# Neighbourhood attention on the sample tokens: scores issued two groups ahead of values, with a shared helper that chains matmul issue order

A Trainium2 kernel in Tile, reviewed for correctness before it was run.

## The reference

~~~python
import math
import jax, jax.numpy as jnp
from jax import lax
import numpy as np
D_MODEL = 1024
BATCH = 1
SEQ = 128
DEPTH = 2
DEC_BATCH = 1
DEC_SEQ = 512
PAST_LEN = 128
GRID_W = 64
D_MIX = D_MODEL
LRU_W = D_MIX // 2
LRU_BLOCKS = 8
LRU_BW = LRU_W // LRU_BLOCKS
LRU_CONV = 4
LRU_C = 8.0
NA_HEADS = 4
NA_HD = 64
NA_W = NA_HEADS * NA_HD
NA_ROWS = 8
NA_COLS = 16
DF_HEADS = 4
DF_HD = 32
DF_VD = 2 * DF_HD
DF_QK_W = DF_HEADS * 2 * DF_HD
DF_V_W = DF_HEADS * DF_VD
D_IN = 2 * LRU_W + 3 * NA_W + 2 * DF_QK_W + DF_V_W
D_CAT = LRU_W + NA_W + DF_V_W
D_FF = 2816
FFN_CONV = 3
QBLOCK = 128
ROPE_BASE = 10000.0
EPS = 1e-6
NEG_INF = -1e30
N_MOD = 6
kernel_name = "hybrid_diffusion_prefix_trunk_step"
def rms_norm(x, g):
    xf = x.astype(jnp.float32)
    y = xf * lax.rsqrt(jnp.mean(xf * xf, axis=-1, keepdims=True) + EPS)
    return (y * g.astype(jnp.float32)).astype(x.dtype)
def modulate(x, shift, scale):
    return x * (1 + scale) + shift
def dwconv_centred(x, w, b):
    k = w.shape[0]
    left = (k - 1) // 2
    y = lax.conv_general_dilated(x, w[:, None, :].astype(x.dtype), window_strides=(1,),
                                 padding=[(left, k - 1 - left)],
                                 dimension_numbers=('NWC', 'WIO', 'NWC'),
                                 feature_group_count=x.shape[-1])
    return y + b.astype(x.dtype)
def in_projection(h, w_in):
    z = h @ w_in
    sizes = (LRU_W, LRU_W, NA_W, NA_W, NA_W, DF_QK_W, DF_QK_W, DF_V_W)
    offs = [int(o) for o in np.cumsum(sizes)[:-1]]
    return jnp.split(z, offs, axis=-1)
def merge_heads(y):
    b, hh, t, d = y.shape
    return y.transpose(0, 2, 1, 3).reshape(b, t, hh * d)
def rglru_coeffs(x, wa, ba, wx, bx, lam):
    b, t, w = x.shape
    xf = x.astype(jnp.float32)
    xb = xf.reshape(b, t, LRU_BLOCKS, LRU_BW)
    r = jax.nn.sigmoid(jnp.einsum('btni,nij->btnj', xb, wa.astype(jnp.float32)).reshape(b, t, w) + ba.astype(jnp.float32))
    i = jax.nn.sigmoid(jnp.einsum('btni,nij->btnj', xb, wx.astype(jnp.float32)).reshape(b, t, w) + bx.astype(jnp.float32))
    log_a = -LRU_C * r * jax.nn.softplus(-lam.astype(jnp.float32))
    a = jnp.exp(log_a)
    return a, jnp.sqrt(-jnp.expm1(2.0 * log_a)) * (i * xf)
def linear_scan(a, b, h0, reverse):
    end = -1 if reverse else 0
    b = b.at[:, end].add(a[:, end] * h0.astype(jnp.float32))
    def combine(e1, e2):
        a1, b1 = e1
        a2, b2 = e2
        return a1 * a2, a2 * b1 + b2
    _, h = lax.associative_scan(combine, (a, b), reverse=reverse, axis=1)
    return h
def lru_bidir(x, gate, p, h0f, h0b):
    af, bf = rglru_coeffs(x, p['lru_wa'][0], p['lru_ba'][0], p['lru_wx'][0], p['lru_bx'][0], p['lru_lambda'][0])
    hf = linear_scan(af, bf, h0f, False)
    ab, bb = rglru_coeffs(x, p['lru_wa'][1], p['lru_ba'][1], p['lru_wx'][1], p['lru_bx'][1], p['lru_lambda'][1])
    hb = linear_scan(ab, bb, h0b, True)
    y = ((hf + hb) * jax.nn.gelu(gate.astype(jnp.float32))).astype(x.dtype)
    return y, hf[:, -1], hb[:, 0]
def blocked_attention(q, k, v):
    nq, d = q.shape[-2], q.shape[-1]
    nb = nq // QBLOCK
    qb = jnp.moveaxis(q.reshape(q.shape[:-2] + (nb, QBLOCK, d)), -3, 0)
    kt = jnp.swapaxes(k, -1, -2)
    def one_block(qi):
        s = jnp.matmul(qi, kt).astype(jnp.float32)
        return jnp.matmul(jax.nn.softmax(s, axis=-1).astype(v.dtype), v)
    o = jnp.moveaxis(lax.map(one_block, qb), 0, -3)
    return o.reshape(o.shape[:-3] + (nq, o.shape[-1]))
def rope_axis(x, pos):
    half = x.shape[-1] // 2
    freqs = ROPE_BASE ** (-jnp.arange(half, dtype=jnp.float32) / half)
    ang = pos[:, None].astype(jnp.float32) * freqs[None, :]
    cos, sin = jnp.cos(ang).astype(x.dtype), jnp.sin(ang).astype(x.dtype)
    x1, x2 = x[..., :half], x[..., half:]
    return jnp.concatenate([x1 * cos - x2 * sin, x2 * cos + x1 * sin], axis=-1)
def rope_2d(x):
    t = jnp.arange(x.shape[-2])
    n = x.shape[-1] // 2
    return jnp.concatenate([rope_axis(x[..., :n], t // GRID_W), rope_axis(x[..., n:], t % GRID_W)], axis=-1)
def na_qkv(q, k, v, p):
    b, t, _ = q.shape
    q = rms_norm(q.reshape(b, t, NA_HEADS, NA_HD), p['na_q_norm']) * (NA_HD ** -0.5)
    k = rms_norm(k.reshape(b, t, NA_HEADS, NA_HD), p['na_k_norm'])
    v = v.reshape(b, t, NA_HEADS, NA_HD)
    return q.transpose(0, 2, 1, 3), k.transpose(0, 2, 1, 3), v.transpose(0, 2, 1, 3)
def df_qkv(q, k, v, p):
    b, t, _ = q.shape
    q = rms_norm(q.reshape(b, t, DF_HEADS, 2, DF_HD), p['df_q_norm']).transpose(0, 2, 3, 1, 4)
    k = rms_norm(k.reshape(b, t, DF_HEADS, 2, DF_HD), p['df_k_norm']).transpose(0, 2, 3, 1, 4)
    v = v.reshape(b, t, DF_HEADS, DF_VD).transpose(0, 2, 1, 3)
    return q, k, v
def diff_combine(o, p, lam_init):
    lv = p['df_lambda'].astype(jnp.float32)
    lam = jnp.exp(jnp.sum(lv[0] * lv[1])) - jnp.exp(jnp.sum(lv[2] * lv[3])) + lam_init
    y = o[:, :, 0] - lam.astype(o.dtype) * o[:, :, 1]
    return rms_norm(y, p['df_subln']) * (1.0 - lam_init)
def neighbourhood_attention(q, k, v, ck, cv, rpb):
    b, hh, t, d = q.shape
    rows_n = t // GRID_W
    kr = min(NA_ROWS, rows_n)
    ncb = GRID_W // NA_COLS
    kbw = 2 * NA_COLS
    rows = jnp.arange(rows_n)
    row_idx = jnp.clip(rows - kr // 2, 0, rows_n - kr)[:, None] + jnp.arange(kr)[None, :]
    cb = jnp.arange(ncb)
    col_idx = jnp.clip(cb * NA_COLS - NA_COLS // 2, 0, GRID_W - kbw)[:, None] + jnp.arange(kbw)[None, :]
    qcol = cb[:, None] * NA_COLS + jnp.arange(NA_COLS)[None, :]
    cstart = jnp.clip(qcol - NA_COLS // 2, 0, GRID_W - NA_COLS)
    kc = col_idx[:, None, :]
    in_win = (kc >= cstart[:, :, None]) & (kc < cstart[:, :, None] + NA_COLS)
    d_col = jnp.clip(kc - qcol[:, :, None] + NA_COLS - 1, 0, 2 * NA_COLS - 2)
    d_row = row_idx - rows[:, None] + NA_ROWS - 1
    bias = rpb[:, d_row[:, None, None, :, None], d_col[None, :, :, None, :]]
    qg = q.reshape(b, hh, rows_n, ncb, NA_COLS, d)
    gi_r, gi_c = row_idx[:, :, None, None], col_idx[None, None, :, :]
    kg = k.reshape(b, hh, rows_n, GRID_W, d)[:, :, gi_r, gi_c]
    vg = v.reshape(b, hh, rows_n, GRID_W, d)[:, :, gi_r, gi_c]
    s_loc = jnp.einsum('bhrcqd,bhrkcwd->bhrcqkw', qg, kg).astype(jnp.float32) + bias.astype(jnp.float32)
    s_loc = jnp.where(in_win[:, :, None, :], s_loc, NEG_INF)
    s_ctx = jnp.einsum('bhrcqd,bhld->bhrcql', qg, ck).astype(jnp.float32)
    n_loc = kr * kbw
    s = jnp.concatenate([s_loc.reshape(b, hh, rows_n, ncb, NA_COLS, n_loc), s_ctx], axis=-1)
    pr = jax.nn.softmax(s, axis=-1).astype(v.dtype)
    p_loc = pr[..., :n_loc].reshape(b, hh, rows_n, ncb, NA_COLS, kr, kbw)
    out = (jnp.einsum('bhrcqkw,bhrkcwd->bhrcqd', p_loc, vg)
           + jnp.einsum('bhrcql,bhld->bhrcqd', pr[..., n_loc:], cv))
    return out.reshape(b, hh, t, d)
def context_mixer(h, p, lam_init):
    b = h.shape[0]
    lx, lg, nq, nk, nv, dq, dk, dv = in_projection(h, p['w_in'])
    zeros = jnp.zeros((b, LRU_W), jnp.float32)
    ya, sf, sb = lru_bidir(dwconv_centred(lx, p['lru_conv_w'], p['lru_conv_b']), lg, p, zeros, zeros)
    q, k, v = na_qkv(nq, nk, nv, p)
    yb = blocked_attention(q, k, v)
    q2, k2, v2 = df_qkv(dq, dk, dv, p)
    o = blocked_attention(q2 * (DF_HD ** -0.5), k2, v2[:, :, None])
    yc = diff_combine(o, p, lam_init)
    y = jnp.concatenate([ya, merge_heads(yb), merge_heads(yc)], axis=-1) @ p['w_out']
    return y, (jnp.stack([sf, sb], axis=1), k, v, k2, v2)
def latent_mixer(h, st, ck, cv, dck, dcv, p, lam_init):
    lx, lg, nq, nk, nv, dq, dk, dv = in_projection(h, p['w_in'])
    ya, _, _ = lru_bidir(dwconv_centred(lx, p['lru_conv_w'], p['lru_conv_b']), lg, p, st[:, 0], st[:, 1])
    q, k, v = na_qkv(nq, nk, nv, p)
    yb = neighbourhood_attention(q, k, v, ck, cv, p['na_rpb'])
    q2, k2, v2 = df_qkv(dq, dk, dv, p)
    q2 = rope_2d(q2) * (DF_HD ** -0.5)
    keys = jnp.concatenate([rope_2d(k2), dck.astype(k2.dtype)], axis=-2)
    vals = jnp.concatenate([v2, dcv.astype(v2.dtype)], axis=-2)[:, :, None]
    yc = diff_combine(blocked_attention(q2, keys, vals), p, lam_init)
    y = jnp.concatenate([ya, merge_heads(yb), merge_heads(yc)], axis=-1) @ p['w_out']
    return y, None
def conv_ffn(h, p):
    u = dwconv_centred(h @ p['ffn_up'], p['ffn_conv_w'], p['ffn_conv_b'])
    val, gate = jnp.split(u, 2, axis=-1)
    return (jax.nn.gelu(gate) * val) @ p['ffn_down']
def trunk_layer(x, mod, mixer_fn, p):
    sh_a, sc_a, g_a, sh_f, sc_f, g_f = jnp.split(mod, N_MOD, axis=-1)
    y, extra = mixer_fn(modulate(rms_norm(x, p['norm_mix']), sh_a, sc_a))
    x = x + g_a * y
    x = x + g_f * conv_ffn(modulate(rms_norm(x, p['norm_ffn']), sh_f, sc_f), p)
    return x, extra
def setup_inputs(seed: int = 0) -> dict:
    key = jax.random.key(seed)
    ks = iter(jax.random.split(key, 40))
    def nrm(shape, s):
        return jax.random.normal(next(ks), shape, jnp.float32) * s
    u = jax.random.uniform(next(ks), (DEPTH, 2, LRU_W), jnp.float32, 0.9, 0.999)
    sa = u ** (1.0 / LRU_C)
    return {
        "x_prompt": nrm((BATCH, SEQ, D_MODEL), 1.0),
        "x_sample": nrm((DEC_BATCH, DEC_SEQ, D_MODEL), 1.0),
        "state_lru": nrm((DEC_BATCH, DEPTH, 2, LRU_W), 0.5),
        "cache_na_k": nrm((DEC_BATCH, DEPTH, NA_HEADS, PAST_LEN, NA_HD), 1.0),
        "cache_na_v": nrm((DEC_BATCH, DEPTH, NA_HEADS, PAST_LEN, NA_HD), 1.0),
        "cache_df_k": nrm((DEC_BATCH, DEPTH, DF_HEADS, 2, PAST_LEN, DF_HD), 1.0),
        "cache_df_v": nrm((DEC_BATCH, DEPTH, DF_HEADS, PAST_LEN, DF_VD), 1.0),
        "c": nrm((DEC_BATCH, D_MODEL), 1.0),
        "c_ctx": nrm((D_MODEL,), 1.0),
        "ada_w": nrm((DEPTH, D_MODEL, N_MOD * D_MODEL), D_MODEL ** -0.5),
        "ada_b": nrm((DEPTH, N_MOD * D_MODEL), 0.02),
        "norm_mix": 1.0 + nrm((DEPTH, D_MODEL), 0.05),
        "norm_ffn": 1.0 + nrm((DEPTH, D_MODEL), 0.05),
        "w_in": nrm((DEPTH, D_MODEL, D_IN), D_MODEL ** -0.5),
        "lru_conv_w": nrm((DEPTH, LRU_CONV, LRU_W), LRU_CONV ** -0.5),
        "lru_conv_b": nrm((DEPTH, LRU_W), 0.01),
        "lru_wa": nrm((DEPTH, 2, LRU_BLOCKS, LRU_BW, LRU_BW), LRU_BW ** -0.5),
        "lru_ba": nrm((DEPTH, 2, LRU_W), 0.01),
        "lru_wx": nrm((DEPTH, 2, LRU_BLOCKS, LRU_BW, LRU_BW), LRU_BW ** -0.5),
        "lru_bx": nrm((DEPTH, 2, LRU_W), 0.01),
        "lru_lambda": jnp.log(sa) - jnp.log1p(-sa),
        "na_q_norm": 1.0 + nrm((DEPTH, NA_HD), 0.05),
        "na_k_norm": 1.0 + nrm((DEPTH, NA_HD), 0.05),
        "na_rpb": nrm((DEPTH, NA_HEADS, 2 * NA_ROWS - 1, 2 * NA_COLS - 1), 0.1),
        "df_q_norm": 1.0 + nrm((DEPTH, DF_HD), 0.05),
        "df_k_norm": 1.0 + nrm((DEPTH, DF_HD), 0.05),
        "df_lambda": nrm((DEPTH, 4, DF_HD), 0.1),
        "df_subln": 1.0 + nrm((DEPTH, DF_VD), 0.05),
        "w_out": nrm((DEPTH, D_CAT, D_MODEL), D_CAT ** -0.5),
        "ffn_up": nrm((DEPTH, D_MODEL, 2 * D_FF), D_MODEL ** -0.5),
        "ffn_conv_w": nrm((DEPTH, FFN_CONV, 2 * D_FF), FFN_CONV ** -0.5),
        "ffn_conv_b": nrm((DEPTH, 2 * D_FF), 0.01),
        "ffn_down": nrm((DEPTH, D_FF, D_MODEL), D_FF ** -0.5),
    }
def reference(x_prompt, x_sample, state_lru, cache_na_k, cache_na_v, cache_df_k, cache_df_v, c, c_ctx,
              ada_w, ada_b, norm_mix, norm_ffn, w_in, lru_conv_w, lru_conv_b, lru_wa, lru_ba, lru_wx, lru_bx,
              lru_lambda, na_q_norm, na_k_norm, na_rpb, df_q_norm, df_k_norm, df_lambda, df_subln, w_out,
              ffn_up, ffn_conv_w, ffn_conv_b, ffn_down):
    y_p = x_prompt
    y_s = x_sample
    s_lru, s_nk, s_nv, s_dk, s_dv = [], [], [], [], []
    for l in range(DEPTH):
        p = dict(w_in=w_in[l], lru_conv_w=lru_conv_w[l], lru_conv_b=lru_conv_b[l], lru_wa=lru_wa[l],
                 lru_ba=lru_ba[l], lru_wx=lru_wx[l], lru_bx=lru_bx[l], lru_lambda=lru_lambda[l],
                 na_q_norm=na_q_norm[l], na_k_norm=na_k_norm[l], na_rpb=na_rpb[l], df_q_norm=df_q_norm[l],
                 df_k_norm=df_k_norm[l], df_lambda=df_lambda[l], df_subln=df_subln[l], w_out=w_out[l],
                 norm_mix=norm_mix[l], norm_ffn=norm_ffn[l], ffn_up=ffn_up[l], ffn_conv_w=ffn_conv_w[l],
                 ffn_conv_b=ffn_conv_b[l], ffn_down=ffn_down[l])
        lam_init = 0.8 - 0.6 * math.exp(-0.3 * l)
        mod_ctx = (jax.nn.silu(c_ctx) @ ada_w[l] + ada_b[l])[None, None, :]
        y_p, (st, nk, nv, dk, dv) = trunk_layer(y_p, mod_ctx, lambda h: context_mixer(h, p, lam_init), p)
        s_lru.append(st)
        s_nk.append(nk)
        s_nv.append(nv)
        s_dk.append(dk)
        s_dv.append(dv)
        mod_lat = (jax.nn.silu(c) @ ada_w[l] + ada_b[l])[:, None, :]
        y_s, _ = trunk_layer(y_s, mod_lat,
                             lambda h: latent_mixer(h, state_lru[:, l], cache_na_k[:, l], cache_na_v[:, l],
                                                    cache_df_k[:, l], cache_df_v[:, l], p, lam_init), p)
    new_state_lru = jnp.stack(s_lru, axis=1)
    new_na_k = jnp.stack(s_nk, axis=1)
    new_na_v = jnp.stack(s_nv, axis=1)
    new_df_k = jnp.stack(s_dk, axis=1)
    new_df_v = jnp.stack(s_dv, axis=1)
    return (y_p, y_s, new_state_lru, new_na_k, new_na_v, new_df_k, new_df_v)
_drawn_inputs = setup_inputs
def setup_inputs(seed=0):
    import zlib
    import numpy as np
    out = dict(_drawn_inputs(seed))
    spreads = {}
    factors = {'cache_na_k': 4.847,
     'cache_na_v': 3.09,
     'cache_df_k': 5.432,
     'cache_df_v': 4.328,
     'lru_ba': 30.063,
     'lru_bx': 8.0,
     'na_q_norm': 8.0,
     'na_rpb': 8.0,
     'df_q_norm': 8.0,
     'df_lambda': 8.0,
     'df_subln': 5.886,
     'ffn_conv_b': 8.0}
    for name, (base, spread) in spreads.items():
        noise = np.random.default_rng([zlib.crc32(name.encode()), seed]).standard_normal(out[name].shape)
        drawn = base * np.exp(spread * noise) if base else spread * noise
        out[name] = __import__('jax').numpy.asarray(drawn.astype(out[name].dtype))
    for name, factor in factors.items():
        out[name] = (out[name] * factor).astype(out[name].dtype)
    return out
~~~

## The kernel before

This version passed the check below.

Parts that the change does not touch are left out, as marked.

~~~python
import math
from contextlib import ExitStack, contextmanager, nullcontext
import numpy as np
import concourse.bass as bass
import concourse.tile as tile
from concourse import mybir
from concourse._compat import with_exitstack
F32 = mybir.dt.float32
FR = mybir.dt.float32r
I32 = mybir.dt.int32
AF = mybir.ActivationFunctionType
OP = mybir.AluOpType
AX = mybir.AxisListType
P = 128
D = 1024
KD = D // P
TP = 128
TS = 512
T = TP + TS
NT = T // P
HALF = ((0, 320), (320, 640), (0, 256), (256, 640))
SEG = ((0, 128, 1), (128, 640, 0))
HSEG = [[(max(a, lo), min(b, hi), s) for a, b, s in SEG if max(a, lo) < min(b, hi)] for lo, hi in HALF]
DEPTH = 2
D_IN = 2560
FF = 2816
EPS = 1e-6
NEG = -1e30
V_ADAB, V_NMIX, V_NFFN, V_CW, V_CB, V_BA, V_BX, V_LAM, V_ST = 0, 48, 56, 64, 80, 84, 92, 100, 108
V_SUB, V_GQ, V_GK, V_R1 = 116, 117, 118, 119
V_W0, V_W1, V_W2, V_FB, V_N = 119, 163, 207, 251, 295
C_COS, C_SIN, C_MASK, C_N = 0, 128, 256, 352
KOFF = (0, 8, 24, 32)
KTYPE = (0, 1, 1, 2)
def shape_constants():
# ... lines 36 to 38 left out
    for a, pos in enumerate((t // 64, t % 64)):
        ang = (pos[:, None].astype(np.float32) * freqs[None, :]).astype(np.float64)
        cos, sin = np.cos(ang).astype(np.float32), np.sin(ang).astype(np.float32)
        for i in range(4):
            s = slice(i * P, i * P + P)
            o = i * 32 + a * 16
            c[:, C_COS + o:C_COS + o + 8] = cos[s]
# ... lines 46 to 48 left out
    col = 15 - np.arange(P) % 16
    for ty, (q0, k0) in enumerate(((0, 0), (16, 8), (48, 32))):
        start = np.clip(q0 + col - 8, 0, 48)[:, None]
        kc = (k0 + np.arange(32))[None, :]
        c[:, C_MASK + ty * 32:C_MASK + ty * 32 + 32] = np.where((kc >= start) & (kc < start + 16), 0.0, NEG)
    return c
def dram(ap, off, dims):
    return bass.AP(tensor=ap.tensor, offset=ap.offset + off, ap=[list(d) for d in dims])
@with_exitstack
def trunk_kernel(ctx: ExitStack, tc: tile.TileContext, A, O):
    nc = tc.nc
    PS = bass.MemoryType.PSUM
    const = ctx.enter_context(tc.tile_pool(name="const", bufs=1))
    tiny = ctx.enter_context(tc.tile_pool(name="tiny", bufs=4))
    gen = ctx.enter_context(tc.tile_pool(name="gen", bufs=8))
    rawp = ctx.enter_context(tc.tile_pool(name="rawp", bufs=2))
    ring = ctx.enter_context(tc.tile_pool(name="ring", bufs=4))
    hpool = ctx.enter_context(tc.tile_pool(name="hpool", bufs=1))
    xpool = ctx.enter_context(tc.tile_pool(name="xpool", bufs=1))
    scratch = ctx.enter_context(tc.tile_pool(name="scratch", bufs=1, space=bass.MemoryType.DRAM))
    ps_m = ctx.enter_context(tc.tile_pool(name="ps_m", bufs=3, space=PS))
    ps_s = ctx.enter_context(tc.tile_pool(name="ps_s", bufs=2, space=PS))
    ps_t = ctx.enter_context(tc.tile_pool(name="ps_t", bufs=2, space=PS))
    ps_a = ctx.enter_context(tc.tile_pool(name="ps_a", bufs=1, space=PS))
    def g_tile(w=T, dt=F32, name="g"):
        t = gen.tile([P, T], dt, tag="g", name=name)
        return t if w == T else t[:, :w]
    def pT_tile(w):
        return gen.tile([P, T], F32, tag="pT", name="pT", bufs=2)[:, :w]
    def raw_tile(name="raw"):
        return rawp.tile([P, 2048], F32, tag="raw", name=name)
    def m_tile():
        return ps_m.tile([P, 512], F32, tag="m", name="m")
    def o_tile():
        return ps_a.tile([P, 512], F32, tag="ada", name="o")
    def t_tile():
        return ps_t.tile([P, 512], F32, tag="t", name="t")
    def s_tile():
        return ps_s.tile([P, 512], F32, tag="s", name="s")
    def copy(eng, out, in_):
# ... lines 89 to 92 left out
        else:
            nc.gpsimd.tensor_copy(out, in_)
    def sub(out, a, b, eng=None):
        (eng or nc.vector).tensor_tensor(out, a, b, op=OP.subtract)
    def rsqrt(v, n, name="rs"):
        yi = tiny.tile([P, max(n, 3)], I32, tag=f"yi{max(n, 3)}", name=name, bufs=2)[:, :n]
        nc.vector.tensor_scalar(yi, v.bitcast(I32), -0.5, float(0x5F3759DF), op0=OP.mult, op1=OP.add)
        y = yi.bitcast(F32)
        w = tiny.tile([P, max(n, 3)], F32, tag=f"yw{max(n, 3)}", name=name + "w", bufs=2)[:, :n]
# ... lines 102 to 106 left out
    ident = const.tile([P, P], F32, name="ident")
    nc.sync.dma_start(ident, A["ident"])
    identr = const.tile([P, P], FR, name="identr")
    nc.vector.tensor_copy(identr, ident)
    ones = const.tile([P, P], F32, name="ones")
    nc.vector.memset(ones, 1.0)
    vec = [const.tile([P, V_N], F32, name=f"vec{l}") for l in range(DEPTH)]
    cT = const.tile([P, KD, 32], F32, name="cT")
    mod = [const.tile([P, 48, 2], F32, name=f"mod{l}") for l in range(DEPTH)]
    scl = [const.tile([P, 2, KD, 2], F32, name=f"scl{l}") for l in range(DEPTH)]
    csp = const.tile([P, 2, 16], F32, name="csp")
    nlam = const.tile([P, DEPTH], F32, name="nlam")
    xt = xpool.tile([P, KD, T], F32, tag="xt", name="xt")
    xd = scratch.tile([DEPTH, P, KD, T], F32, name="xd")
    ssqt = const.tile([P, T], F32, name="ssq")
    ssq = [ssqt[:, lo:hi] for lo, hi in HALF]
    nstate = const.tile([P, DEPTH, 2, 4], F32, name="nstate")
    cin = g_tile(P, name="cin")
    nc.sync.dma_start(cin[0:8], dram(A["c"], 0, ((128, 8), (1, 128))))
    nc.sync.dma_start(cin[8:16], dram(A["c_ctx"], 0, ((128, 8), (1, 128))))
    h = [hpool.tile([P, KD, T], FR, tag=f"h{i}", name=f"pre{i}").bitcast(F32).rearrange("p k t -> p (k t)")
         for i in range(2)]
    xin = [h[0][:, t * D:t * D + D] for t in range(NT)]
    for t in range(NT):
        src = A["x_prompt"] if t == 0 else A["x_sample"]
        nc.sync.dma_start(xin[t], dram(src, max(t - 1, 0) * P * D, ((D, P), (1, D))))
    def rows_in(l, groups, at0, row=None):
        if row is None:
            row = g_tile(P, name="vr")
        top = 0
        for at, src, off, n in groups:
            if n > 0:
                nc.sync.dma_start(row[at - at0:at - at0 + n], dram(A[src], off, ((128, n), (1, 128))))
            else:
                n = 1
                nc.sync.dma_start(row[at - at0:at - at0 + 1].rearrange("p (h d) -> p h d", h=2),
                                  dram(A[src], off, ((64, 1), (0, 2), (1, 64))))
            top = at - at0 + n
        return row, top, at0
    def rows_out(l, rows):
        row, n, at = rows
        pt = s_tile()
        nc.tensor.transpose(pt[:, :n], row[:n, :], ident[:n, :n])
        copy("v", vec[l][:, at:at + n], pt[:, :n])
    def vecs_a(l):
        return rows_in(l, ((V_ADAB, "ada_b", l * 6144, 48), (V_NMIX, "norm_mix", l * D, 8),
                           (V_NFFN, "norm_ffn", l * D, 8)), 0)
    def vecs_b(l, row=None):
        return rows_in(l, ((V_CW, "lru_conv_w", l * 2048, 16), (V_CB, "lru_conv_b", l * 512, 4),
                           (V_BA, "lru_ba", l * 1024, 8), (V_BX, "lru_bx", l * 1024, 8),
                           (V_LAM, "lru_lambda", l * 1024, 8), (V_ST, "state_lru", l * 1024, 8)), V_CW, row)
    def vecs_c(l):
        return rows_in(l, ((V_SUB, "df_subln", l * 64, 0), (V_GQ, "na_q_norm", l * 64, 0),
                           (V_GK, "na_k_norm", l * 64, 0)), V_SUB)
    def vecs_d(l):
        return [rows_in(l, ((V_W0, "ffn_conv_w", l * 6 * FF, 88),), V_W0),
                rows_in(l, ((V_W2, "ffn_conv_w", l * 6 * FF + 88 * 128, 44), (V_FB, "ffn_conv_b", l * 2 * FF, 44)), V_W2)]
    def ada_load(l, g, k, w):
        nc.sync.dma_start(w, dram(A["ada_w"], (l * D + k * P) * 6144 + g * 2048, ((6144, P), (1, 2048))))
        return w
    def gemv4(acc, k, w):
        head = None
        for q in range(4):
            with later(-2000 if q else 0), (tc.issue_after(head) if q else nullcontext()):
                head = nc.tensor.matmul(acc[32 * q:32 * q + 32], cT[:, k], w(q), start=(k == 0),
                                        stop=(k == KD - 1)).ins
        return head
    def ada_group(l, g):
        acc = ps_a.tile([P, 512], F32, tag="ada", name="ada")
        for k in range(KD):
            w = ada_load(l, g, k, raw_tile("adaw"))
            with later(50 if l and g == 0 else 0):
                gemv4(acc, k, lambda q: w[:, q * 512:q * 512 + 512])
            yield
        row = g_tile(512, name="adar")
        copy("a", row, acc)
        pt = s_tile()
        for u in range(4):
            nc.tensor.transpose(pt[:, u * P:u * P + P], row[:, u * P:u * P + P], ident)
        o = mod[l][:, g * 16:g * 16 + 16, :]
        for s in range(2):
            nc.vector.tensor_tensor(
                o[:, :, s].rearrange("p (g u) -> p u g", u=4),
                pt.rearrange("p (u g c) -> p u g c", u=4, g=4)[:, :, :, s],
                vec[l][:, V_ADAB + g * 16:V_ADAB + g * 16 + 16].rearrange("p (g u) -> p u g", u=4), op=OP.add)
        if g in (0, 2):
            ada_scale(l, g // 2, 0, KD)
    def ada_scale(l, w, k0, k1):
        sc = mod[l][:, 8 + 24 * w + k0:8 + 24 * w + k1]
        at = V_NFFN if w else V_NMIX
        for s in range(2):
            nc.vector.scalar_tensor_tensor(scl[l][:, w, k0:k1, s], sc[:, :, s], 1.0, vec[l][:, at + k0:at + k1],
                                           op0=OP.add, op1=OP.mult)
    def ada_first(part, ws):
        acc = o_tile()
        pt = acc[:, P:2 * P]
        for k in range(KD):
            gemv = gemv4(acc[:, :P], k, lambda q: ws[k][part][:, q // 2, q % 2 * P:q % 2 * P + P])
        row = g_tile(P, name="adar")
        copy("a", row, acc[:, :P])
        nc.tensor.transpose(pt, row, ident)
        for v in range(2):
            at = v * 8 + part * 2
            nc.vector.tensor_tensor(mod[0][:, at:at + 2, :], pt.rearrange("p (v g c) -> p v g c", v=2, g=2)[:, v, :, 0:2],
                                    vec[0][:, V_ADAB + at:V_ADAB + at + 2, None].to_broadcast([P, 2, 2]), op=OP.add)
        ada_scale(0, 0, part * 2, part * 2 + 2)
        return gemv
    @contextmanager
    def later(n):
        tc.cur_priority += n
        yield
# ... lines 218 to 222 left out
    def cols(x, k, lo, hi):
        if k is None:
            return x[:, 0, lo:hi], x[:, 1, lo:hi]
        return x[0][:, k, lo:hi], x[1][:, k, lo:hi]
    def mm3(out, pairs):
        n = len(pairs)
        for i, (st, mv) in enumerate(pairs):
            nc.tensor.matmul(out, st[0], mv[0], start=(i == 0), stop=False)
            nc.tensor.matmul(out, st[0], mv[1], start=False, stop=False)
            nc.tensor.matmul(out, st[1], mv[0], start=False, stop=(i == n - 1))
    def mm3_all(groups, ks, total=None):
        total = total or ks
        for k in ks:
            for out, st, mv in groups:
                a, b = st(k), mv(k)
                nc.tensor.matmul(out, a[0], b[0], start=(k == total[0]), stop=False)
# ... lines 239 to 243 left out
    def norm_stats(hf):
        lo, hi = HALF[hf]
        starts = list(range(0, hi - lo - P, P)) + [hi - lo - P]
        nb = len(starts)
        pt = t_tile()
        for b, at in enumerate(starts):
            nc.tensor.matmul(pt[:, b:b + 1], ssq[hf][:, at:at + P], ones[:, 0:1], start=True, stop=True)
        v = tiny.tile([P, 3], F32, tag="nv", name="nv", bufs=2)[:, :nb]
        nc.vector.tensor_scalar(v, pt[:, :nb], 1.0 / D, EPS, op0=OP.mult, op1=OP.add)
        spread(hf, rsqrt(v, nb, "nr"), [lo + at for at in starts])
    def spread(hf, r, starts):
        lo, hi = HALF[hf]
        rbs[hf] = t_tile()
        at = lo
        for b, t0 in enumerate(starts):
            t1 = min(t0 + P, hi)
            dg = g_tile(P, name="dg")
            nc.vector.tensor_scalar(dg, ident, r[:, b:b + 1], None, op0=OP.mult)
            nc.tensor.matmul(rbs[hf][:, at - lo:t1 - lo], ones, dg[:, at - t0:t1 - t0], start=True, stop=True)
            at = t1
    def norm_apply(xt, l, which, hf, h, ks=range(KD), keep=None):
        lo, hi = HALF[hf]
        sh = 0 if which == 0 else 24
        for k in ks:
            x = keep[k % 4][:, k // 4 * 320:k // 4 * 320 + 320] if keep else g_tile(hi - lo, name="xn")
            rb = rbs[hf][:, :hi - lo]
            hk, lk = h[0][:, k, lo:hi], h[1][:, k, lo:hi]
            if hf % 2 == 0:
                applied = nc.vector.tensor_tensor(x, xt[:, k, lo:hi], rb, op=OP.mult).ins
                for a, b, s in HSEG[hf]:
                    xs = x[:, a - lo:b - lo]
                    nc.scalar.activation(xs, xs, AF.Identity, bias=mod[l][:, sh + k, s:s + 1],
                                         scale=scl[l][:, which, k, s:s + 1])
                copy("a" if keep else "va"[k % 2], hk, x)
                sub(lk, x, hk.bitcast(F32), nc.gpsimd if keep and k < 6 else None)
                continue
            bs = mod[l][:, sh + k, 0:1]
            nc.vector.scalar_tensor_tensor(x, xt[:, k, lo:hi], scl[l][:, which, k, 0:1], rb, op0=OP.mult, op1=OP.mult)
            if k % 4 == 2:
                nc.scalar.activation(x, x, AF.Identity, bias=bs)
                copy("a", hk, x)
                sub(lk, x, hk.bitcast(F32), nc.gpsimd)
            else:
                nc.scalar.activation(hk, x, AF.Identity, bias=bs)
                nc.vector.scalar_tensor_tensor(lk, x, bs, hk.bitcast(F32), op0=OP.add, op1=OP.subtract)
        return applied if hf % 2 == 0 else None
    def norm_half(xt, l, which, hf, h):
        norm_stats(hf)
        norm_apply(xt, l, which, hf, h)
    pt = t_tile()
    nc.tensor.transpose(pt[:, :16], cin[0:16, :], ident[:16, :16])
    nc.vector.memset(cT, 0.0)
    sg = tiny.tile([P, 16], F32, tag="sg", name="sg")
    nc.scalar.activation(sg, pt[:, :16], AF.Sigmoid)
    nc.vector.tensor_tensor(cT[:, :, 0:2].rearrange("p k s -> p s k"),
                            sg.rearrange("p (s k) -> p s k", s=2),
                            pt[:, :16].rearrange("p (s k) -> p s k", s=2), op=OP.mult)
    def lx_load(l, pairs=range(2)):
        raws = []
        for jp in pairs:
            raw = raw_tile("lx").rearrange("p (k c) -> p k c", k=8)
            for k in range(0, KD, 2):
                nc.sync.dma_start(raw[:, k:k + 2], dram(A["w_in"], (l * D + k * P) * D_IN + jp * 256,
                                                        ((D_IN, P), (P * D_IN, 2), (1, 256))))
# ... lines 308 to 317 left out
    def unit(src, k, eng="a", home=None):
        wh, wl = [home(f"w{x}") if home else ring.tile([P, 1024], FR, tag=f"w{x}", name=f"w{x}") for x in "hl"]
# ... lines 320 to 332 left out
    def h_tiles():
        return [hpool.tile([P, KD, T], FR, tag=f"h{i}", name=f"h{i}") for i in range(2)]
    vl = [vec[l][:, V_LAM:V_LAM + 8] for l in range(DEPTH)]
    def lru_consts(l):
        w = [tiny.tile([P, 8], F32, tag=f"sp{i}", name=f"sp{i}", bufs=1) for i in range(4)]
# ... lines 338 to 354 left out
    with tc.tile_pool(name="pro", bufs=1) as pro:
        raws = lx_load(0, [0])
        units = [unit(raws[j], 8) for j in range(2)]
        ws = [pro.tile([P, 2048], F32, name=f"pro{k}") for k in range(KD - 1)]
        ws = [[w[:, i * 512:i * 512 + 512] for i in range(4)] for w in ws]
        ws7 = ring.tile([P, 1024], F32, tag="wh", name="pro7")
# ... lines 361 to 367 left out
        late = vecs_b(0, ring.tile([P, 1024], F32, tag="wl", name="rows")[:, :P])
        first = job_load(0)
        v = tiny.tile([P, NT], F32, tag="nv5", name="nv5", bufs=1)
# ... lines 371 to 402 left out
    def attn_consts(l, mix):
        cst = mix.tile([P, C_N], F32, name="cst")
        gna = mix.tile([P, 64], F32, name="gna")
        gdf = mix.tile([P, 2, 32], F32, name="gdf")
# ... lines 407 to 413 left out
        e = tiny.tile([P, 2], F32, tag="lam", name="lam", bufs=1)
# ... lines 415 to 425 left out
        rope = [mix.tile([P, 2, 4, 32], F32, name=f"rope{w}") for w in range(2)]
# ... lines 427 to 435 left out
    def wsplit(raw, nk, ncol, by_k=False, home=None):
        raw = raw[:, :nk * ncol].rearrange("p (k c) -> p k c", k=nk)
        kk, cc = (nk // 2, ncol) if by_k else (nk, ncol // 2)
        parts = [unit(raw[:, i * kk:i * kk + kk] if by_k else raw[:, :, i * cc:i * cc + cc], kk, home=home)
                 for i in range(2)]
        def get(k, c0, c1):
            i = k // kk if by_k else c0 // cc
            k, o = (k - i * kk, 0) if by_k else (k, i * cc)
# ... lines 444 to 450 left out
    def load_x(l):
        xt = xpool.tile([P, KD, T], F32, tag="xt", name="xt")
# ... lines 453 to 487 left out
    def up_weights(l, i):
# ... lines 489 to 501 left out
        w = ring.tile([P, 1024], FR, tag="ws", name="ws", bufs=1)
# ... lines 503 to 512 left out
    def mixer(xt, l, h, mix, ada, pre):
# ... lines 514 to 517 left out
        def big(name, dt=F32):
            return mix.tile([P, 2, T], dt, tag="big", name=name, bufs=8)
        def zb(name, dt=F32):
            return mix.tile([P, 2, T], dt, tag="zb", name=name, bufs=3)
        def z_tile(name):
            return mix.tile([P, 256], F32, tag="z", name=name, bufs=2)
        def small(name):
            return tiny.tile([P, 1], F32, tag=name, name=name)
# ... lines 526 to 544 left out
        gw0 = [ring.tile([P, 1024], FR, tag=t, name="g" + t).rearrange("p (k c) -> p k c", k=8) for t in ("wh", "wl")]
        gw0 = gate_weights(*gw0, graw[:, :, :, 0].rearrange("p k d j c -> p (k d) j c"))
        def feat_half(st, hf, use):
# ... lines 548 to 550 left out
            use(lo, hi, ps)
        def lx_halves(*jh, groups=None):
            if not groups:
                groups = lx_groups(h, units, *jh)
# ... lines 555 to 558 left out
        def act(*args, **kw):
            i = nc.scalar.activation(*args, **kw)
            if tail:
                tc.add_manual_dep(i.ins, tail[-1].ins.name, mybir.DependencyInfo(
# ... lines 563 to 576 left out
        def lru_gates(j):
            xc = state[j]
            xh, xl = [gen.tile([P, T], FR, tag="pT", name=f"xs{i}", bufs=2) for i in range(2)]
# ... lines 580 to 659 left out
        naset = xpool.tile([P, KD * T], F32, tag="xt", name="naset")
# ... lines 661 to 676 left out
        dvc = mix.tile([P, 256], F32, name="dvc")
        dkp = mix.tile([P, 256], F32, name="dkp")
        nvd = scratch.tile([TS, 256], F32, name=f"nvd{l}")
        t2d = scratch.tile([60, 16, 48], F32, name=f"t2d{l}")
# ... lines 681 to 713 left out
        def normed_chunk(nh, hd):
            z = flat(zb("z")).rearrange("p (t c) -> p t c", t=NT)
            v = tiny.tile([P, NT * nh], F32, tag=f"v{nh}", name="v", bufs=2)
# ... lines 717 to 723 left out
            zv = z.rearrange("p t (h d) -> p (t h) d", h=nh)
            nc.vector.tensor_tensor(zv, zv, r[:, :, None].to_broadcast([P, NT * nh, hd]), op=OP.mult)
            return z
        def transpose2(z):
            pt = t_tile()
            for f in range(2):
                nc.tensor.transpose(pt[:, f * P:f * P + P], z[:, f * P:f * P + P], ident)
            return pt[:, :256]
        copy("v", kc, heads(transpose2(kcr), 2))
        def out_cache(name, x, nh, hd):
            nc.sync.dma_start(dram(O[name], l * 32768, ((hd, P), (P * hd, nh), (1, hd))), heads(x, nh))
        gq = vec[l][:, V_GQ:V_GQ + 1]
        gk = vec[l][:, V_GK:V_GK + 1]
        def na_q():
            z = normed_chunk(4, 64)
            for t in range(NT):
# ... lines 740 to 744 left out
                for f in range(2):
                    o = qb[:, f, :, 6 - 2 * i:8 - 2 * i, :][:, :, ::-1, ::-1].rearrange("p b r c -> p r b c")
                    nc.scalar.activation(o, pt[:, f * P:f * P + P].rearrange("p (r b c) -> p r b c", r=2, b=4),
                                         AF.Copy, scale=gq)
        def na_k():
            z = normed_chunk(4, 64)
            ko = z_tile("ko")
            nc.vector.tensor_tensor(heads(ko, 4), heads(z[:, 0], 4), gna[:, None, :].to_broadcast([P, 4, 64]),
                                    op=OP.mult)
            out_cache("nk", ko, 4, 64)
            for t in range(NT):
                nc.scalar.activation(kt[:, :, t * P:t * P + P], heads(transpose2(z[:, t]), 2), AF.Copy, scale=gk)
        def na_v(t0, n, ps):
            for t in range(t0, t0 + n):
# ... lines 759 to 762 left out
                else:
                    v = z_tile("nv")
                    copy("a", v, src)
                    nc.sync.dma_start(nvd[(t - 1) * P:t * P, :], v)
        def df_qk(w):
            z = normed_chunk(8, 32)
            z0 = heads(z[:, 0], 8)
            nc.vector.tensor_tensor(z0, z0, gdf[:, w][:, None, :].to_broadcast([P, 8, 32]), op=OP.mult)
            if w == 1:
                out_cache("dk", z[:, 0], 8, 32)
# ... lines 773 to 778 left out
            for a in range(2):
                for e in range(2):
                    nc.gpsimd.tensor_tensor(o6[:, :, :, a, e], i6[:, :, :, a, 1 - e],
                                            s5[:, :, None, a, e].to_broadcast([P, 4, 8, 8]), op=OP.mult)
            z4 = zs.rearrange("p t (h d) -> p t h d", h=8)
            nc.vector.tensor_tensor(z4, z4, tb[:, 0][:, :, None, :].to_broadcast([P, 4, 8, 32]), op=OP.mult)
            nc.vector.tensor_tensor(zs, zs, z2, op=OP.add)
            return z
        def stack(src, lead):
            st = g_tile(512, FR, name="st").rearrange("p (h w d) -> p h w d", h=4, w=4)
            hi, lo = (st[:, :, 0::3], st[:, :, 1:3]) if lead else (st[:, :, 0::2], st[:, :, 1::2])
            src = heads(src, 4)[:, :, None].to_broadcast([P, 4, 2, 32])
            copy("a", hi, src)
            sub(lo, src, hi.bitcast(F32))
            pt = t_tile()
            for hc in range(4):
                nc.tensor.transpose(pt[:, hc * P:hc * P + P].bitcast(FR), st[:, hc].rearrange("p w d -> p (w d)"),
                                    identr)
            return heads(pt, 4)
        def df_k():
            dkr = g_tile(256, name="dkr")
            nc.sync.dma_start(heads(dkr, 8), cache("cache_df_k", 8, 32))
            z = df_qk(1)
            copy("v", dkp, z[:, 0])
            ks = []
            for f in range(2):
                kf = [big("ks", FR) for _ in range(2)]
                for t in range(NT):
                    pt = stack((z[:, t + 1] if t < 4 else dkr)[:, f * P:f * P + P], True)
                    for i in range(2):
                        copy("av"[i], kf[i][:, :, t * P:t * P + P], pt[:, 2 * i:2 * i + 2])
                ks.append([kf[hc // 2][:, hc % 2] for hc in range(4)])
            return ks
        def df_v(t, n, ps):
            copy("a", flat(dv[:, t:t + n]), ps)
            if t == 0:
                out_cache("dv", dv[:, 0], 4, 64)
        def transposed(p, nch):
            pT = pT_tile(nch * P)
            for c0 in range(0, nch, 4):
                n = min(4, nch - c0)
                pt = t_tile()
                for c in range(n):
                    nc.tensor.transpose(pt[:, c * P:c * P + P], p[:, (c0 + c) * P:(c0 + c + 1) * P], ident)
                copy("a", pT[:, c0 * P:(c0 + n) * P], pt[:, :n * P])
            return pT
        def normalised(p, src, nm, sm, scale=1.0):
            nc.scalar.activation(p, src, AF.Exp, bias=nm, scale=scale, accum_out=sm)
            nc.vector.reciprocal(sm, sm)
            nc.vector.tensor_scalar(p, p, sm, None, op0=OP.mult)
        def na_prompt():
            for f in range(2):
                o = t_tile()
                for i in range(2):
                    rows = slice(i * 64, i * 64 + 64)
                    s = s_tile()[:, :P]
                    nc.tensor.matmul(s, qp[rows, f], kt[rows, f, :P], start=True, stop=True)
                    nm, sm = small("nm"), small("sm")
                    nc.vector.reduce_max(nm, s, axis=AX.X, negate=True)
                    p = g_tile(P, name="p")
                    normalised(p, s, nm, sm)
                    nc.tensor.matmul(o[rows, :P], vp[:, f * P + i * 64:f * P + i * 64 + 64], transposed(p, 1),
                                     start=True, stop=True)
                copy("a", yna[:, f, :P], o[:, :P])
        def na_sample():
            nc.vector.memset(biases[1][:, :, 256:], 0.0)
            bias = biases[1]
            for f in range(2):
                for cb in range(4):
                    ty = KTYPE[cb]
                    if cb != 2:
                        bias = biases[bias is biases[0]]
                        for i in range(2):
                            bl = bias[:, i, :256].rearrange("p (r c) -> p r c", r=8)
                            nc.sync.dma_start(bl, dram(t2d, (f * 2 + i) * 15 * 768 + (16, 8, 0)[ty],
                                                       ((48, P), (768, 8), (1, 32))))
                            mk = cst[:, C_MASK + ty * 32:C_MASK + ty * 32 + 32]
                            nc.gpsimd.tensor_tensor(bl, bl, mk[:, None, :].to_broadcast([P, 8, 32]), op=OP.add)
                    vg = vgs[cb % 2]
                    for ck in range(2):
                        nc.sync.dma_start(vg[:, ck], dram(nvd, (ck * 256 + KOFF[cb]) * 256 + f * P,
                                                          ((16384, 4), (256, 32), (1, P))))
                    o = t_tile()
                    pTs = []
                    for i in range(2):
                        rows = slice(i * 64, i * 64 + 64)
                        s = s_tile()[:, :384]
                        q = qb[rows, f, cb].rearrange("p r c -> p (r c)")
                        kl = kt[rows, f, TP:].rearrange("p (r c) -> p r c", r=8)[:, :, KOFF[cb]:KOFF[cb] + 32]
                        nc.tensor.matmul(s[:, :256], q, kl, start=True, stop=True)
                        nc.tensor.matmul(s[:, 256:], q, kc[rows, f], start=True, stop=True)
                        nm, sm = small("nm"), small("sm")
                        p = g_tile(384, name="p")
                        nc.vector.tensor_tensor_reduce(p, s, bias[:, i], -1.0, 3e38, OP.add, OP.min, nm)
                        normalised(p, p, nm, sm, -1.0)
                        pTs.append(transposed(p, 3))
                    for ck in range(3):
                        for i in range(2):
                            c0 = f * P + i * 64
                            vv = vg[:, ck, i * 64:i * 64 + 64] if ck < 2 else vc[:, c0:c0 + 64]
                            nc.tensor.matmul(o[i * 64:i * 64 + 64, :P], vv, pTs[i][:, ck * P:ck * P + P],
                                             start=(ck == 0), stop=(ck == 2))
                    dst = yna[:, f, TP:].rearrange("p (r b c) -> p r b c", r=8, b=4)[:, :, cb][:, ::-1, ::-1]
                    copy("a", dst, o[:, :P].rearrange("p (r c) -> p r c", r=8))
        na_q()
        na_k()
        tok_chunk(na_v)
        if l == 0:
            for r in vecs_d(0):
                rows_out(0, r)
        yna = big("yna")
        with later(400):
            na_prompt()
        na_sample()
        ks = df_k()
        with later(-100):
            zq = df_qk(0)
        dv = flat(big("dv")).rearrange("p (t c) -> p t c", t=NT)
        tok_chunk(df_v)
        finish([ada])
        subln = vec[l][:, V_SUB:V_SUB + 1]
        qs2 = flat(zb("qs", FR))
        qss = [heads(qs2[:, i * 512:i * 512 + 512], 4) for i in range(2)]
        yts = [ssqt]
        r0s = [tiny.tile([P, NT, 2], F32, tag="r0", name="r0", bufs=2) for f in range(2)]
        def df_scores(f, b):
            c = slice(f * P, f * P + P)
            if b == 0:
                kps = heads(g_tile(512, FR, name="kp"), 4)
                copy("a", kps, stack(dkp[:, c], True))
            qs = qss[(f * NT + b) % 2]
            copy("a", qs, stack(zq[:, b, c], False))
            nk, nb, w = (1, 1, P) if b == 0 else (5, 2, 320)
            out = []
            for hc in range(4):
                if f == 0 and b in (1, 2, 3):
                    at = (b % 2 * 4 + hc) * T
                    e = naset[:, at:at + T]
                elif f == 0 or b == 0:
                    e = g_tile(nk * P, name="e")
                else:
                    pair = pair if hc % 2 else big("e")
                    e = pair[:, hc % 2]
                nm, sm = 3e38, small("sm")
                for u in range(nb):
                    s = s_tile()[:, :w]
                    kk = kps[:, hc] if b == 0 else ks[f][hc][:, u * w:u * w + w]
                    nc.tensor.matmul(s, qs[:, hc], kk, start=True, stop=True)
                    acc = small("nm")
                    nc.vector.tensor_scalar(e[:, u * w:u * w + w], s, -1.0, nm, op0=OP.mult, op1=OP.min,
                                            accum_out=acc)
                    nm = acc
                nc.scalar.activation(e, e, AF.Exp, bias=nm, scale=-1.0, accum_out=sm)
                out.append((e, sm))
            return out
        def df_values(f, b, es):
            nk = 1 if b == 0 else 5
            r0 = r0s[f]
            pTs = []
            for i in range(2):
                (e0, s0), (e1, s1) = es[2 * i:2 * i + 2]
                nc.vector.reciprocal(r0[:, b, i:i + 1], s0)
                nc.vector.reciprocal(s1, s1)
                cf = small("cf")
                nc.vector.scalar_tensor_tensor(cf, s0, nlam[:, l:l + 1], s1, op0=OP.mult, op1=OP.mult)
                nc.vector.scalar_tensor_tensor(e0, e1, cf, e0, op0=OP.mult, op1=OP.add)
                pTs.append(transposed(e0, nk))
            o = o_tile()
            for ck in range(nk):
                for i in range(2):
                    c0 = f * P + i * 64
                    vv = dv[:, 0 if b == 0 else ck + 1, c0:c0 + 64] if ck < 4 else dvc[:, c0:c0 + 64]
                    nc.tensor.matmul(o[i * 64:i * 64 + 64, :P], vv,
                                     pTs[i][:, ck * P:ck * P + P], start=(ck == 0), stop=(ck == nk - 1))
            ob = z_tile("ob")[:, :P]
            copy("a", ob, o[:, :P])
            pt = t_tile()[:, :P]
            nc.tensor.transpose(pt, ob, ident)
            nc.vector.tensor_tensor(heads(yts[f][:, b * P:b * P + P], 2), heads(pt, 2),
                                    r0[:, b, :, None].to_broadcast([P, 2, 64]), op=OP.mult)
        def df_norm(f):
            yt = yts[f]
            sq = g_tile(name="sq")
            nc.scalar.activation(sq, yt, AF.Square)
            v = tiny.tile([P, 10], F32, tag="yv", name="yv", bufs=2)
# ... lines 964 to 966 left out
            nc.vector.tensor_scalar(rs, rs, 1.0 - lam_init, None, op0=OP.mult)
            nc.vector.tensor_tensor(heads(yt, 10), heads(yt, 10), rs[:, :, None].to_broadcast([P, 10, 64]), op=OP.mult)
        def df_cat(f):
            for b0, b1 in ((0, 4), (4, 5)):
                pt = t_tile()
                for b in range(b0, b1):
                    nc.tensor.transpose(pt[:, (b - b0) * P:(b - b0 + 1) * P], yts[f][:, b * P:b * P + P], ident)
# ... lines 974 to 977 left out
        def df_run(f, es):
            for b in range(NT):
                with later((-200, 200)[f]):
                    nxt = df_scores(f, b + 1) if b + 1 < NT else df_scores(1, 0) if f == 0 else None
                df_values(f, b, es)
# ... lines 983 to 998 left out
        cat = h_tiles()
        for jp, src in ((2, yna), (0, glgs[0]), (1, glgs[1])):
            for u in range(2):
                o = [x[:, 2 * jp + u] for x in cat]
                copy("av"[jp == 2], o[0], src[:, u])
                sub(o[1], src[:, u], o[0].bitcast(F32), nc.gpsimd if jp < 2 else None)
        yts.append(zb("yt")[:, 0])
        df_run(1, es)
        df_norm(1)
# ... lines 1008 to 1011 left out
        def out_parts(batch, w, src, ks, m0, stats, ps=m_tile):
            groups = []
            for mm, hf in batch:
                lo, hi = HALF[hf]
# ... lines 1016 to 1052 left out
    def ffn(xt, l, h, fp, ada, last, pre, keep, rows):
        tx = [fp.tile([P, 12, 320], FR, name=f"tx{i}") for i in range(2)]
# ... lines 1055 to 1058 left out
        def halves():
            db = tiny.tile([P, 4], F32, tag="db", name="db", bufs=1)
# ... lines 1061 to 1063 left out
            xs = []
            def cut(dst, x):
                copy("a", dst[0], x)
                sub(dst[1], x, dst[0].bitcast(F32))
# ... lines 1068 to 1172 left out
        def d_unit(k0, nk, m0):
            raw = fp.tile([P, 4, 256], F32, tag="rawd", name="rawd")[:, :nk]
# ... lines 1175 to 1185 left out
        class Direct(Up):
            def __init__(self, i, wt):
                self.i, self.wt = i, wt
                self.r = [fp.tile([P, T], F32, tag=f"act{v}", name="raw", bufs=8) for v in range(2)]
        def direct(parts, bs):
# ... lines 1191 to 1197 left out
            return groups
        def evac(parts, groups, half):
            for (u, v), g in zip(parts, groups):
                copy("a", u.r[v][:, half], g[0])
        acts = []
        def act_tile():
            acts.append([fp.tile([P, T], FR, tag=f"act{w}", name=f"act{w}", bufs=8) for w in range(2)])
# ... lines 1205 to 1303 left out
    for l in range(DEPTH):
        last = l + 1 == DEPTH
        ada = chain(ada_group(l, 1), ada_group(l, 2))
        with tc.tile_pool(name="mix", bufs=1) as mix:
# ... lines 1308 to 1312 left out
        with tc.tile_pool(name="ffn", bufs=1) as fp:
            h, pre = ffn(xt, l, h, fp, ada, last, pre, keep, None if last else rows)
_INS = ["x_prompt", "x_sample", "state_lru", "cache_na_k", "cache_na_v", "cache_df_k", "cache_df_v", "c", "c_ctx",
# ... lines 1316 to 1318 left out
_OUTS = [("yp", (1, 128, 1024)), ("ys", (1, 512, 1024)), ("st", (1, 2, 2, 512)), ("nk", (1, 2, 4, 128, 64)),
         ("nv", (1, 2, 4, 128, 64)), ("dk", (1, 2, 4, 2, 128, 32)), ("dv", (1, 2, 4, 128, 64))]
def kernel(**inputs):
# ... lines 1322 to 1328 left out
    for name, a in data.items():
        a = np.ascontiguousarray(a)
        arrays[f"in_{name}_dram"] = a
        ins[name] = nc.dram_tensor(f"in_{name}_dram", a.shape, mybir.dt.from_np(a.dtype), kind="ExternalInput").ap()
    for i, (name, shape) in enumerate(_OUTS):
        outs[name] = nc.dram_tensor(f"out_{i}_dram", shape, F32, kind="ExternalOutput").ap()
# ... lines 1335 to 1339 left out
~~~

## The change

The eight (head pair, column block) groups of `na_sample` are split into `score(g)` and `value(g)`. Scores run two groups ahead, so the softmax of one group overlaps the value products of another. A helper `run`, factored out of `gemv4`, keeps a list of matmuls back to back on the tensor engine with raised priority and `issue_after`. It alternates row halves in the score products and column halves in the value products, so small matmuls on different parts of the array follow each other. The last value product of group g is the point after which the scores of g+2 issue.

~~~diff
--- before.py
+++ after.py
@@ -163,15 +163,16 @@
                 rows_in(l, ((V_W2, "ffn_conv_w", l * 6 * FF + 88 * 128, 44), (V_FB, "ffn_conv_b", l * 2 * FF, 44)), V_W2)]
     def ada_load(l, g, k, w):
         nc.sync.dma_start(w, dram(A["ada_w"], (l * D + k * P) * 6144 + g * 2048, ((6144, P), (1, 2048))))
         return w
+    def run(products, head=None):
+        for args, kw in products:
+            with later(-2000 if head else 0), (tc.issue_after(head) if head else nullcontext()):
+                head = nc.tensor.matmul(*args, **kw).ins
+        return head
     def gemv4(acc, k, w):
-        head = None
-        for q in range(4):
-            with later(-2000 if q else 0), (tc.issue_after(head) if q else nullcontext()):
-                head = nc.tensor.matmul(acc[32 * q:32 * q + 32], cT[:, k], w(q), start=(k == 0),
-                                        stop=(k == KD - 1)).ins
-        return head
+        return run([((acc[32 * q:32 * q + 32], cT[:, k], w(q)), dict(start=(k == 0), stop=(k == KD - 1)))
+                    for q in range(4)])
     def ada_group(l, g):
         acc = ps_a.tile([P, 512], F32, tag="ada", name="ada")
         for k in range(KD):
             w = ada_load(l, g, k, raw_tile("adaw"))
@@ -841,46 +842,62 @@
                                      start=True, stop=True)
                 copy("a", yna[:, f, :P], o[:, :P])
         def na_sample():
             nc.vector.memset(biases[1][:, :, 256:], 0.0)
-            bias = biases[1]
-            for f in range(2):
-                for cb in range(4):
-                    ty = KTYPE[cb]
-                    if cb != 2:
-                        bias = biases[bias is biases[0]]
-                        for i in range(2):
-                            bl = bias[:, i, :256].rearrange("p (r c) -> p r c", r=8)
-                            nc.sync.dma_start(bl, dram(t2d, (f * 2 + i) * 15 * 768 + (16, 8, 0)[ty],
-                                                       ((48, P), (768, 8), (1, 32))))
-                            mk = cst[:, C_MASK + ty * 32:C_MASK + ty * 32 + 32]
-                            nc.gpsimd.tensor_tensor(bl, bl, mk[:, None, :].to_broadcast([P, 8, 32]), op=OP.add)
-                    vg = vgs[cb % 2]
-                    for ck in range(2):
-                        nc.sync.dma_start(vg[:, ck], dram(nvd, (ck * 256 + KOFF[cb]) * 256 + f * P,
-                                                          ((16384, 4), (256, 32), (1, P))))
-                    o = t_tile()
-                    pTs = []
+            bias = [biases[1]]
+            groups = [(f, cb) for f in range(2) for cb in range(4)]
+            vals = {}
+            def score(g, head=None):
+                f, cb = groups[g]
+                ty = KTYPE[cb]
+                if cb != 2:
+                    bias[0] = biases[bias[0] is biases[0]]
                     for i in range(2):
-                        rows = slice(i * 64, i * 64 + 64)
-                        s = s_tile()[:, :384]
-                        q = qb[rows, f, cb].rearrange("p r c -> p (r c)")
-                        kl = kt[rows, f, TP:].rearrange("p (r c) -> p r c", r=8)[:, :, KOFF[cb]:KOFF[cb] + 32]
-                        nc.tensor.matmul(s[:, :256], q, kl, start=True, stop=True)
-                        nc.tensor.matmul(s[:, 256:], q, kc[rows, f], start=True, stop=True)
-                        nm, sm = small("nm"), small("sm")
-                        p = g_tile(384, name="p")
-                        nc.vector.tensor_tensor_reduce(p, s, bias[:, i], -1.0, 3e38, OP.add, OP.min, nm)
-                        normalised(p, p, nm, sm, -1.0)
-                        pTs.append(transposed(p, 3))
-                    for ck in range(3):
-                        for i in range(2):
-                            c0 = f * P + i * 64
-                            vv = vg[:, ck, i * 64:i * 64 + 64] if ck < 2 else vc[:, c0:c0 + 64]
-                            nc.tensor.matmul(o[i * 64:i * 64 + 64, :P], vv, pTs[i][:, ck * P:ck * P + P],
-                                             start=(ck == 0), stop=(ck == 2))
-                    dst = yna[:, f, TP:].rearrange("p (r b c) -> p r b c", r=8, b=4)[:, :, cb][:, ::-1, ::-1]
-                    copy("a", dst, o[:, :P].rearrange("p (r c) -> p r c", r=8))
+                        bl = bias[0][:, i, :256].rearrange("p (r c) -> p r c", r=8)
+                        nc.sync.dma_start(bl, dram(t2d, (f * 2 + i) * 15 * 768 + (16, 8, 0)[ty],
+                                                   ((48, P), (768, 8), (1, 32))))
+                        mk = cst[:, C_MASK + ty * 32:C_MASK + ty * 32 + 32]
+                        nc.gpsimd.tensor_tensor(bl, bl, mk[:, None, :].to_broadcast([P, 8, 32]), op=OP.add)
+                vg = vgs[cb % 2]
+                for ck in range(2):
+                    nc.sync.dma_start(vg[:, ck], dram(nvd, (ck * 256 + KOFF[cb]) * 256 + f * P,
+                                                      ((16384, 4), (256, 32), (1, P))))
+                ss, products = [], []
+                for i in range(2):
+                    rows = slice(i * 64, i * 64 + 64)
+                    s = s_tile()[:, :384]
+                    ss.append(s)
+                    q = qb[rows, f, cb].rearrange("p r c -> p (r c)")
+                    kl = kt[rows, f, TP:].rearrange("p (r c) -> p r c", r=8)[:, :, KOFF[cb]:KOFF[cb] + 32]
+                    products += [((s[:, :256], q, kl), dict(start=True, stop=True)),
+                                 ((s[:, 256:], q, kc[rows, f]), dict(start=True, stop=True))]
+                run([products[i] for i in (0, 2, 1, 3)], head)
+                ps = []
+                for i in range(2):
+                    nm, sm = small("nm"), small("sm")
+                    p = g_tile(384, name="p")
+                    nc.vector.tensor_tensor_reduce(p, ss[i], bias[0][:, i], -1.0, 3e38, OP.add, OP.min, nm)
+                    normalised(p, p, nm, sm, -1.0)
+                    ps.append(p)
+                vals[g] = vg, ps
+            def value(g):
+                f, cb = groups[g]
+                vg, ps = vals.pop(g)
+                o = t_tile()
+                pTs = [transposed(p, 3) for p in ps]
+                head = run([((o[i * 64:i * 64 + 64, :P],
+                              vg[:, ck, i * 64:i * 64 + 64] if ck < 2 else vc[:, f * P + i * 64:f * P + i * 64 + 64],
+                              pTs[i][:, ck * P:ck * P + P]), dict(start=(ck == 2), stop=(ck == 0)))
+                            for ck in (2, 1, 0) for i in (1, 0)])
+                dst = yna[:, f, TP:].rearrange("p (r b c) -> p r b c", r=8, b=4)[:, :, cb][:, ::-1, ::-1]
+                copy("a", dst, o[:, :P].rearrange("p (r c) -> p r c", r=8))
+                return head
+            score(0)
+            score(1)
+            for g in range(8):
+                head = value(g)
+                if g + 2 < 8:
+                    score(g + 2, head)
         na_q()
         na_k()
         tok_chunk(na_v)
         if l == 0:
~~~

## The check

The check is the build for the chip, then a run in the instruction-level simulator with its race detector on. The run must end, and the outputs must be finite and agree with the reference within bounds. The ways it can end:

A. it passes
B. a data race: two accesses to the same memory (SBUF, PSUM or DRAM) that nothing orders, a PSUM bank conflict among them
C. a semaphore race: a wait that different increments can meet, or an increment or clear that is not ordered with a wait and can change what the wait sees
D. deadlock or hang: instructions wait on each other for ever, whether the build finds the cycle, the simulator stops, or the run times out
E. NaN or inf turns up in an output or on the way
F. wrong values: finite, but they differ from the reference by more than the check allows
G. a read of memory that was never written or still holds another tile's data, or an access out of bounds
H. the build refuses the kernel: no space, an operand or instruction that the hardware rules do not allow, or a check of the builder such as low-precision accumulation
I. the chip stops the program with an error

## The review, before the run

**Slots of tag "s" (2 banks).** The order `products[i] for i in (0, 2, 1, 3)` writes both s tiles before either is complete, so both slots must be free together.
- In code order, each earlier s tile (those of `rows_out`, `na_prompt` and the transposes of `ada_group` among them) has had its last reader before `score` starts.
- The previous `score` ends with both `tensor_tensor_reduce` reads.
- Peak is 2 of 2. Every `issue_after` edge points to a matmul earlier in the code: `head` comes from `value(g)`, and the edge goes to `score(g + 2)`. No cycle can close, and the -2000 priority cannot overtake the first-write order within a tag.

**Slots of tag "g" (8).** `p` now lives from `score(g)` to `value(g)`.
- `score(0)` and `score(1)` hold 4. `value(0)` reads 2, then `score(2)` takes 2. The peak is 4, where it used to be about 1.
- No g tile in the code shown stays live across `na_sample`. `ada_group` creates `adar` after its last `yield` in the loop, so a suspended generator holds none.
- The later `df_run` already needs 8 at the step into `df_scores(1, 0)` (four old `e`, four new). That leaves little chance of a hidden long-lived g tile in omitted lines.

**Tags "t" and "pT" (2 each).** `o = t_tile()` is called first but first written after both transposes, as before. The order is pt, pt, o, then the next group. The two pT tiles are freed by the six value products before the next `value` fills its own. This is unchanged in count.

**`vgs`, two buffers.** `vgs[cb % 2]` is written in `score(g)` and read in `value(g)`. `score(g + 2, head)` rewrites the same buffer and stands after `value(g)` in the code, so the write-after-read is traced and waited for. Four column blocks per f keep parity equal to g % 2. A lead of three would have broken this; two does not.

**`biases`.** Toggled in `score` only, in the same sequence as before: 0, 1, 1, 0, then 1, 0, 0, 1. The read `bias[0][:, i]` is in the same `score`, so the later toggle cannot reach it. At cb == 2 the type equals that of cb == 1 (`KTYPE`), with the same f. The memset of `biases[1]` still precedes its first use.

**`nm`, `sm`.** Four slots each. Both are finished inside `normalised`, before `value`, so the longer life of `p` does not extend them.

**PSUM flags.** In `value` the sum now runs ck = 2, 1, 0 with `start=(ck == 2)`, `stop=(ck == 0)`, which matches. The i = 1 and i = 0 groups are open together in one bank but on partitions 64–127 and 0–63. By the Trainium skill's PSUM page, a start clears bits only in the quadrants it writes, so neither loses its sum. In `score`, each half is a single start/stop product on its own columns. The second start clears bits but not data, and nothing accumulates later.

**Array tiles and collisions.** Score products on rows 0–63 write s0 and those on rows 64–127 write s1. Adjacent row tiles therefore target different banks, which is what the PSUM page asks for. The vector engine reads s only after both products, a traced dependency.

**Ordering by NoSync edges.** They only add issue order within one engine. All data dependencies remain traced by access, so no semaphore is lost.

**`gemv4`.** `run` gives the same four products, flags and returned instruction. `w(q)` is only slicing, so evaluating it early changes nothing. The test `if head` is false only for the first product.

**Numerics.** Same operands; only the order of three partial sums changes.

**Least trust.** The "g" and "s" slot counts beside omitted lines: a g tile held across the attention section, or an s tile left open by a generator, could make the build report a deadlock. The counts above leave 4 spare g slots and no open s tile.

Chances: A 0.88, B 0.02, C 0.01, D 0.04, E 0.005, F 0.02, G 0.01, H 0.01, I 0.005.

Forecast: A

## The result

The version passed the check. It also gave the right result on a Trainium2 chip.

## Which parts matter

Each of these was run through the same check:

- the change without its part at lines 845 to 882 (from `bias = biases[1]`) of the kernel before: passed the check

## Why

The check passed with the whole change, and also without the part from `bias = biases[1]`. That second run keeps the old `na_sample` and leaves only `run` and the rewritten `gemv4`. It shows that the helper, as `gemv4` calls it without a starting `head`, holds on its own. It does not separate the pieces of the new `na_sample`; the reasons below come from the code.

**Value buffers.** `vg = vgs[cb % 2]` is filled in `score(g)` and read in `value(g)`.
- With four column blocks per f, `cb % 2` equals g % 2, so g and g + 2 share a buffer.
- The loop runs `head = value(g)` before `score(g + 2, head)`. The refill therefore stands after the reads in the code, and the traced write-after-read makes the DMA wait.
- A third `score(2)` ahead of the loop would refill buffer 0 before `value(0)` in the code. The accesses would still be ordered, but `value(0)` would read group 2's values: finite and wrong (not run).

**Bias buffers.** `bias[0] = biases[bias[0] is biases[0]]` is evaluated only in `score`, giving 0, 1, 1, 0 for f = 0 and 1, 0, 0, 1 for f = 1, as before. The reader `bias[0][:, i]` is in the same call. A read deferred to `value(g)`, which stands after `score(g + 1)`, would have seen a later group's bias in five of the eight groups (not run).

**Score banks.** `[products[i] for i in (0, 2, 1, 3)]` opens both s tiles at once, which is exactly the 2 buffers of `ps_s`.
- Earlier in the code stand the two `tensor_tensor_reduce` reads of the previous `score`, which free the slots.
- Later stand this call's first two products, which wait for those slots.
- The edge from `head` also points backwards, to the last matmul of `value(g)`. No waiter stands in front of its holder.

**Probability tiles.** `ps.append(p)` keeps two g tiles per group until `value`.
- Two scores give 4 tiles. `value(0)` reads two of them before `score(2)` first writes two more.
- The tag has 8 buffers, and this code holds 4. The lead costs two g tiles per group.

**PSUM bits.** The value sum runs ck = 2, 1, 0, and the flags were turned with it: `dict(start=(ck == 2), stop=(ck == 0))`.
- The two open sums lie on partitions 0–63 and 64–127 of one bank. The Trainium skill's page on PSUM says that a start clears bits only in the quadrants written, so neither start disturbs the other sum.
- Left at `start=(ck == 0)`, the last product of each half would have overwritten the two before it, and the first of those would have met whatever bits an earlier use left (not run).
- In a score bank, the 256-column product is a whole sum in one instruction, issued before the context product, and nothing accumulates afterwards. Clearing its bits therefore does no harm.

**Helper.** `run` passes `head` to `issue_after` from the second product on, as `gemv4` did with `q`, and returns the last instruction. With a starting `head`, the first product is chained too, which only the new `score` uses.

**Not settled.** The definitions of `biases` and `vgs` and the end of `later` are left out above. Whether the change is faster is not shown.

## On a chip

The version also gave the right result on a Trainium2 chip, so for that run little is left open. In general, the Trainium skill's PSUM page says that writes from different row tiles into one bank and quadrant at the same time raise an error or silently spoil sums. The score products avoid this by alternating row halves between two s tiles, and nothing shown says whether the simulator would catch a slip there.

## The review in hindsight

The forecast of a pass was right. A central step was the parity argument for the value buffers: "A lead of three would have broken this; two does not." It placed the refill after the read in the code rather than trusting the priorities. The count of s slots ("Peak is 2 of 2") and the direction of every `issue_after` edge closed the deadlock case. The turned start and stop flags were checked against the reversed order of ck.

One support is weaker than it reads. The review argues from `df_run` needing 8 g tiles that a hidden long-lived g tile is unlikely. That need arises after `na_sample`, so it excludes only tiles that are still live there. A tile held across `na_sample` and released before `df_run` would not be excluded by it. The stronger ground is the count of 4 out of 8, which leaves 4 to spare.

## What to carry to other kernels

When a loop is split so that one stage runs ahead, list each buffer that crosses between stages. For one that the kernel rotates by its own index, like `vgs[cb % 2]`, check that its refill stands after its last read in the code; the lead may not exceed the number of buffers. Recount slots for tiles whose life became longer and for tiles now opened together. When an accumulation order is reversed, check that its start and stop flags moved with it.
